# A change to a kernel

A Trainium2 kernel in Tile. Each change is traced through the code before it is run; then its result is given, and at the end why.

## The inputs

From the reference program:

~~~python
D_MODEL = 1024
BATCH = 1
SEQ = 256
DEPTH = 2
HEAD_DIM = 64
ROPE_THETA = 500000.0
ROT_DIM = HEAD_DIM // 4
BLOCK = 128
EPS = 1e-6
NEG = -1e30
DILATED_PATTERNS = ((128, 1), (512, 4), (2048, 16))
A_HEADS_PER_GROUP = 4
A_HEADS = A_HEADS_PER_GROUP * len(DILATED_PATTERNS)
A_WIDTH = A_HEADS * HEAD_DIM
A_OUT = A_HEADS_PER_GROUP * HEAD_DIM
B_HEADS = 4
B_QK_WIDTH = B_HEADS * 2 * HEAD_DIM
B_V_DIM = 2 * HEAD_DIM
B_V_WIDTH = B_HEADS * B_V_DIM
POOL_WINDOWS = (2, 4, 8, 16)
C_GROUPS = len(POOL_WINDOWS)
C_GROUP_DIM = 128
C_WIDTH = C_GROUPS * C_GROUP_DIM
N_BRANCH = 3
OFF_QA = 0
OFF_KA = OFF_QA + A_WIDTH
OFF_VA = OFF_KA + A_WIDTH
OFF_QB = OFF_VA + A_WIDTH
OFF_KB = OFF_QB + B_QK_WIDTH
OFF_VB = OFF_KB + B_QK_WIDTH
OFF_C = OFF_VB + B_V_WIDTH
OFF_G = OFF_C + C_WIDTH
IN_COLS = OFF_G + N_BRANCH * D_MODEL
D_FF = 3584
N_EXPERTS = 8
TOP_K = 2
N_DENSE = (DEPTH + 1) // 2
N_MOE = DEPTH // 2
kernel_name = "hybrid_dilated_diff_pool_moe_block"
~~~

The reference program's inputs, by name, type and shape:

~~~text
x: float32 [1, 256, 1024]
positions: int32 [1, 256]
norm1_g: float32 [2, 1024]
w_in: float32 [2, 1024, 7424]
b_gate: float32 [2, 3, 1024]
diff_lambda: float32 [2, 4, 64]
diff_subln_g: float32 [2, 128]
pool_w: float32 [2, 4, 128, 128]
pool_scale: float32 [2, 512]
w_proj_a: float32 [2, 256, 1024]
w_proj_b: float32 [2, 512, 1024]
w_proj_c: float32 [2, 512, 1024]
w_out: float32 [2, 1024, 1024]
norm2_g: float32 [2, 1024]
ffn_w_gate: float32 [1, 1024, 3584]
ffn_w_up: float32 [1, 1024, 3584]
ffn_w_down: float32 [1, 3584, 1024]
moe_router: float32 [1, 1024, 8]
moe_w_gate: float32 [1, 8, 1024, 3584]
moe_w_up: float32 [1, 8, 1024, 3584]
moe_w_down: float32 [1, 8, 3584, 1024]
final_norm_g: float32 [1024]
~~~

## The kernel

This version passes the check below. Parts that the changes do not touch are left out, as marked.

~~~python
import math
from contextlib import ExitStack, nullcontext
import numpy as np
import concourse.bass as bass
import concourse.tile as tile
from concourse import mybir
from concourse._compat import with_exitstack
F32 = mybir.dt.float32
F32R = mybir.dt.float32r
BF16 = mybir.dt.bfloat16
I32 = mybir.dt.int32
AF = mybir.ActivationFunctionType
OP = mybir.AluOpType
AX = mybir.AxisListType
T, DM, DEPTH, HD = 256, 1024, 2, 64
NT, KD = T // 128, DM // 128
EPS, NEG = 1e-6, -1e30
AH = 12
OFF_QA, OFF_KA, OFF_VA, OFF_QB, OFF_KB, OFF_VB, OFF_C, OFF_G = 0, 768, 1536, 2304, 2816, 3328, 3840, 4352
DFF, NE = 3584, 8
NBF = DFF // 512
BLOCKS = ((0, 1024), (1024, 1024), (2048, 1024), (3072, 512))
POOL_WINDOWS = (2, 4, 8, 16)
DIL = ((128, 1), (512, 4), (2048, 16))
SCALE = HD ** -0.5
PI = math.pi
def _constants():
    parts, off = [], {}
    def put(name, a):
        off[name] = (sum(p.shape[1] for p in parts), a.shape[1])
        parts.append(np.ascontiguousarray(a, dtype=np.float32))
# ... lines 32 to 44 left out
        cnt = np.minimum(t + 1, w).astype(np.float32)
        b = np.where((s <= t) & (s > t - w), np.float32(1) / cnt, np.float32(0)) - (s == t)
        put(f"band{g}", np.concatenate([b[:128], b[128:, 128:]], axis=1))
    put("iota", np.tile(np.arange(1, 129), (128, 1)))
    put("tri", i[:, None] < i[None, :])
    put("num", np.tile(np.arange(NE), (128, 1)))
    put("pow", np.tile(2.0 ** np.arange(NE), (128, 1)))
    put("low", np.tile((np.arange(NE)[None, :] < np.arange(NE)[:, None]).reshape(1, -1), (128, 1)))
    put("inv", np.tile(500000.0 ** (-np.arange(0, 16, 2) / 16.0), (128, 1)))
    return np.concatenate(parts, axis=1), off
def _two_pi_parts(n, bits):
    parts, rest = [], 2 * PI
    for _ in range(n):
        e = math.floor(math.log2(rest)) - bits + 1
        c = math.floor(rest / 2.0 ** e) * 2.0 ** e
        parts.append(c)
        rest -= c
    return parts + [rest]
class Cols:
    def __init__(self, pieces, per):
        self.pieces, self.per = pieces, per
    def at(self, k, i, n=128):
        return [a[:, k % self.per, i * n:(i + 1) * n] for a in self.pieces[k // self.per]]
    def dest(self, k, n, i):
        return [a[:, k % self.per:k % self.per + n, i * 128:(i + 1) * 128] for a in self.pieces[k // self.per]]
@with_exitstack
def trunk(ctx: ExitStack, tc: tile.TileContext, coff, cst, x, positions, norm1_g, w_in, b_gate, diff_lambda,
# ... lines 72 to 75 left out
    ACT, DVE, TEN = mybir.EngineType.Activation, mybir.EngineType.DVE, mybir.EngineType.PE
    V, S, G, PE = nc.vector, nc.scalar, nc.gpsimd, nc.tensor
    WARM = (4, 7, 3, 8)
    RA, RB, WA, WB, LROPE, LC, TAB, LBT = 3, 3, 1, 2, 2, 2, 2, 1
    CAPS = {"tmp": 4, "P": 6, "PT": 3, "A": 2, "B": 2}
    AHEAD, AHEAD2 = 4, 3
    NRAW, NRAW2, NRAW3, NPAIR = 3, 5, 2, 3
    cp = ctx.enter_context(tc.tile_pool(name="const", bufs=1))
    wp = ctx.enter_context(tc.tile_pool(name="weights", bufs=1))
    sp = ctx.enter_context(tc.tile_pool(name="state", bufs=1))
    pp_cm = [tc.tile_pool(name="psum", bufs=4, space=bass.MemoryType.PSUM)]
    pp = [pp_cm[0].__enter__()]
    ctx.enter_context(tc.manual_schedule())
    def acc():
        return pp[0].tile([128, 512], F32, tag="acc", name="acc")
    def tmp():
        return pp[0].tile([128, 512], F32, tag="tmp", name="tmp")
    def gu():
        return pp[0].tile([128, 1024], F32, tag="gu", name="gu", bufs=2)
    plan, halves = [], []
    def by_tiles(src):
        return src.rearrange("(k p) c -> p k c", p=128)
    def by_rows(src):
        return src.rearrange("(p k) c -> p k c", p=128)
    def use_views(views, fn, wide=False, expert=None, source=None):
        plan.append(("w", [len(raws)], fn))
        raws.append(views)
        experts.append(expert)
        sources.append(source)
        n = sum(v.shape[1] * v.shape[2] for v in views)
        step = n if wide else 1024
        halves.extend((len(raws) - 1, o, step) for o in range(0, n, step))
        first.append(len(halves) - n // step)
    def use(src, fn):
        use_views([by_tiles(src)], fn)
    def use_group(srcs, fn):
        ids = []
        for s in srcs:
            use(s, None)
            ids += plan.pop()[1]
        plan.append(("g", ids, fn))
    def do(fn, *a):
        plan.append(("f", fn, a))
    raws, first, experts, sources = [], [], [], []
    raw_t, conv_t = {}, {}
    st = {"dma": 0, "conv": 0, "hi": 0, "rate": 2, "half": 0}
    rings = []
    def pump(limit=1 << 30):
        while st["dma"] < min(len(raws), limit):
            u = st["dma"]
            ring = next((q for q in rings if q[3] < q[2]), None)
            if ring is None:
                return
            ring[3] += 1
            r = ring[0].tile([128, 2048], F32, tag=ring[1], name=ring[1], bufs=ring[2])
            o = 0
            for v in sources[u]() if sources[u] else raws[u]:
                nk, c = v.shape[1], v.shape[2]
                rk = r[:, o:o + nk * c].rearrange("p (k c) -> p k c", k=nk)
                for a, b in ((0, 2), (2, 4)) if limit == 1 else ((0, nk),):
                    nc.sync.dma_start(rk[:, a:b], v[:, a:b])
                o += nk * c
            raw_t[u] = (r, ring)
            st["dma"] += 1
    def let_go(u):
        ring = raw_t.pop(u)[1]
        if ring[1] == "hTl":
            rings.remove(ring)
        ring[3] -= 1
        pump()
    def unless_few(engine, e):
        if e is None or "few" not in R:
            return nullcontext()
        return tc.If((R["few"][engine] & (1 << e)) == 0)
    def converted(tag):
        return wp.tile([128, 2048], F32R, tag=tag, name=tag, bufs=NPAIR)
    def convert_hi(upto):
        while st["hi"] < min(upto, len(halves)):
            u, o, n = halves[st["hi"]]
            if o == 0:
                st["wh"] = converted("wh")
            hi = st["wh"][:, o:o + n]
            with unless_few(ACT, experts[u]):
                S.activation(hi, raw_t[u][0][:, o:o + n], AF.Copy)
            conv_t[st["hi"]] = hi
            st["hi"] += 1
    def convert(upto):
        while st["conv"] < min(upto, len(halves)):
            j = st["conv"]
            u, o, n = halves[j]
            c = raws[u][0].shape[2]
            convert_hi(j + 1)
            hi = conv_t[j]
            if o == 0:
                st["wl"] = converted("wl")
            lo = st["wl"][:, o:o + n]
            raw = raw_t[u][0][:, o:o + n]
            with unless_few(DVE, experts[u]):
                V.tensor_tensor(lo, raw, hi.bitcast(F32), op=OP.subtract)
            conv_t[j] = [t.rearrange("p (k c) -> p k c", c=c) for t in (hi, lo, raw)[:2 if experts[u] is None else 3]]
            st["conv"] += 1
            if experts[u] is None and (j + 1 == len(halves) or halves[j + 1][0] != u):
                let_go(u)
    bg = []
    def ready(lag=1, when=None, **holds):
        return lag, when, holds
    def add_bg(name, gen, prio=5):
        it = [name, gen, prio, 0, None, {}, {}]
        bg.append(it)
        bg.sort(key=lambda t: t[2])
        advance(it)
    def advance(it):
        it[5] = it[6]
        try:
            lag, when, holds = next(it[1]) or ready()
            it[3], it[4], it[6] = st["half"] + lag, when, holds
        except StopIteration:
            bg.remove(it)
    def allowed(it, rush=False):
        if it[4] is not None and not it[4]() or not rush and it[3] > st["half"]:
            return False
        return all(n + sum(o[5].get(k, 0) for o in bg if o is not it) <= CAPS[k] for k, n in it[6].items())
    def step_bg():
        st["half"] += 1
        n = st["rate"]
        for it in list(bg):
            if n and allowed(it):
                advance(it)
                n -= 1
    def pending(pre):
        return any(it[0].startswith(pre) for it in bg)
    def finish_bg(name=""):
        while pending(name):
            it = next((it for it in bg if it[0].startswith(name) and allowed(it, True)), None)
            if it is None:
                it = next(it for it in bg if allowed(it, True))
            advance(it)
            st["half"] += 1
    def ahead(j):
        return AHEAD if halves[j][2] == 1024 else AHEAD2
    def run_plan():
        for op in plan:
            if op[0] == "f":
                op[1](*op[2])
                continue
            js = [j for u in op[1] for j in range(first[u], first[u + 1] if u + 1 < len(first) else len(halves))]
            if op[0] == "w":
                for h, j in enumerate(js):
                    convert(j + ahead(j))
                    op[2](h, *conv_t.pop(j))
                    if experts[halves[j][0]] is not None:
                        let_go(halves[j][0])
                    step_bg()
            else:
                def get(n):
                    convert(js[n] + 1)
                    return conv_t[js[n]]
                op[2](get, js[0])
                for j in js:
                    conv_t.pop(j)
                step_bg()
        for q in (plan, halves, raws, first, experts, sources):
            q.clear()
        st.update(dma=0, conv=0, hi=0)
    def mm3(ps, xh, xl, wh, wl, start, stop):
        PE.matmul(ps, xh, wl, start=start, stop=False)
        PE.matmul(ps, xh, wh, start=False, stop=False)
        PE.matmul(ps, xl, wh, start=False, stop=stop)
    def split(hi, lo, src, scale=None):
        split_hi(hi, src, scale)
        split_lo(hi, lo, src, scale)
    def split_hi(hi, src, scale):
        S.activation(hi, src, AF.Copy, scale=1.0 if scale is None else scale)
    def split_lo(hi, lo, src, scale):
        if scale is None:
            V.tensor_tensor(lo, src, hi.bitcast(F32), op=OP.subtract)
        else:
            V.scalar_tensor_tensor(lo, src, scale, hi.bitcast(F32), op0=OP.mult, op1=OP.subtract)
    def const(name, lo=0, hi=None):
        o, n = coff[name]
        return cst[:, o + lo:o + (n if hi is None else hi)]
    def load_const(name, pool=None):
        t = (pool or cp).tile([128, coff[name][1]], F32, tag=name, name=name)
        nc.sync.dma_start(t, const(name))
        return t
    xt = [sp.tile([128, DM], F32, tag=f"x{i}", name=f"x{i}") for i in range(NT)]
    def bcast(src, n, tag, bufs=1, pool=None):
        t = (pool or sp).tile([128, n], F32, tag=tag, name=tag, bufs=bufs)
        nc.sync.dma_start(t, bass.AP(tensor=src.tensor, offset=src.offset, ap=[[0, 128], [1, n]]))
        return t
    def gain(src):
        return bcast(src, DM, "gain")
    junk = cp.tile([128, 256], BF16, tag="junk", name="junk")
    V.memset(junk, 0.0)
    def warm(n):
        p = tmp()
        for _ in range(2 * n):
            PE.matmul(p[:, :256], junk[:, :128], junk, start=True, stop=True)
    def small(n, name, dt=F32, bufs=2):
        return sp.tile([128, n], dt, tag=name, name=name, bufs=bufs)
    def rsqrt(ssq, n, mean, mul=1.0, step=lambda: None):
        v = small(n, f"rv{n}")
        V.tensor_scalar(v, ssq[:, 0:n], -0.5 / mean, -0.5 * EPS, op0=OP.mult, op1=OP.add)
        step()
        r = small(n, f"rr{n}")
        V.tensor_scalar(r.bitcast(I32), v.bitcast(I32), -0.5, float(0x5f3759df - 2 ** 30 - 2 ** 22), op0=OP.mult, op1=OP.add)
        step()
        a = small(n, f"ra{n}")
        for it in range(3):
            V.tensor_tensor(a, r, r, op=OP.mult)
            step()
            V.tensor_tensor(a, a, v, op=OP.mult)
            step()
            V.scalar_tensor_tensor(r, a, 1.5, r, op0=OP.add, op1=OP.mult)
            step()
        if mul != 1.0:
            V.tensor_scalar(r, r, mul, None, op0=OP.mult)
        return r
    def columns(src, name):
        t = small(KD, name, bufs=1)
        nc.sync.dma_start(t, src.rearrange("(k p) -> p k", p=128))
        return [t[:, k:k + 1] for k in range(KD)]
    def gained(i, n):
        if n == 0:
            st["y", i] = sp.tile([128, DM], F32, tag="nat", name="nat", bufs=2)
        c = slice(n * 512, (n + 1) * 512)
        V.tensor_tensor(st["y", i][:, c], xt[i][:, c], st["gb"][:, c], op=OP.mult)
    def add(i, n, ps):
        c = slice(n * 512, (n + 1) * 512)
        V.tensor_tensor(xt[i][:, c], xt[i][:, c], ps[n][i], op=OP.add)
    def squares(i, n):
        if (i, n) == (0, 0):
            st["ssq"] = small(2 * NT, "ssq")
            st["sq"] = tmp()
        S.activation(st["sq"], xt[i][:, n * 512:(n + 1) * 512], AF.Square,
                     accum_out=st["ssq"][:, n * 2 + i:n * 2 + i + 1])
    def inv_rms(step=lambda: None):
        q = st["ssq"]
        V.tensor_tensor(q[:, 0:2], q[:, 0:2], q[:, 2:4], op=OP.add)
        step()
        st["r"] = rsqrt(q, NT, DM, step=step)
    def of(r, i):
        return r[:, i:i + 1]
    def transposed(y, i, dst, k0, scale=None, bank=tmp):
        p = bank()
        for k in range(4):
# ... lines 322 to 332 left out
    def new_hT():
        return Cols([[sp.tile([128, KD, T], F32R, tag=t, name=t) for t in ("hTh", "hTl")]], KD)
    def pieces(pool, tag, bufs, n):
        return Cols([[pool.tile([128, 2, T], F32R, tag=tag, name="cols", bufs=bufs) for _ in range(2)]
                     for _ in range(n // 2)], 2)
    def begin_T(i, bank=tmp, halves=(0, 1), raw=False, scale=None):
        if i == 0:
            st["hT"] = st["new"]()
        for h in halves:
            transposed((xt[i] if raw else st["y", i])[:, h * 512:(h + 1) * 512], i, st["hT"], h * 4, scale, bank)
# ... lines 343 to 375 left out
    def table(func):
        t = small(1, "table")
        S.activation(t, junk[:, 0:1], func)
    def first_group(ps, bank, start=False, func=None):
        def mm(i, hs, k, last=False):
            group_mm(ps[i], st["hT"], hs, k * 2, i, k == 0, last)
# ... lines 382 to 415 left out
    def group_mm(ps, hT, hs, k0, i, start, stop):
        k = k0
        nk = sum(h[0].shape[1] for h in hs)
        for hi, lo in hs:
            for kk in range(hi.shape[1]):
                xh, xl = hT.at(k, i)
                mm3(ps, xh, xl, hi[:, kk], lo[:, kk], start and k == k0, stop and k == k0 + nk - 1)
                k += 1
    trig = {}
    def rope_tables():
# ... lines 426 to 428 left out
        a = cp.tile([128, NT, 8], F32, tag="ang", name="ang")
# ... lines 430 to 432 left out
        n = cp.tile([128, NT, 8], F32, tag="angn", name="angn")
        ni = cp.tile([128, NT, 8], I32, tag="angi", name="angi")
# ... lines 435 to 447 left out
        for nm, sc in (("sin", 1.0), ("half", 0.5)):
            trig[nm] = cp.tile([128, NT, 8], F32, tag=nm, name=nm)
            S.activation(trig[nm], a, AF.Sin, scale=sc)
        yield True
        c = cp.tile([128, NT, 8], F32, tag="cos", name="cos")
# ... lines 453 to 456 left out
    def rest(gen):
        yield ready(TAB)
        for pause in gen:
            if pause:
                yield ready()
    def rope(z):
        for i in range(NT):
# ... lines 464 to 467 left out
            t = [mpa.tile([128, 8, 8], F32, tag=f"rt{j}", name=f"rt{j}") for j in range(4)]
# ... lines 469 to 474 left out
    def mixer(l):
        L = {}
        lam_init = 0.8 - 0.6 * math.exp(-0.3 * l)
        def mt(shape, tag, bufs=1, dt=F32):
            return (mp if tag in ("qk", "gate") else mpa).tile(shape, dt, tag=tag, name=tag, bufs=bufs)
# ... lines 480 to 508 left out
            def half(h, hi, lo):
                if h == 0:
                    state["ps"] = [acc(), acc()]
                hT = L["hT"]
                nk = hi.shape[1]
                k0 = state.get("k", 0)
                state["k"] = k0 + nk
                for i in range(NT):
                    group_mm(state["ps"][i][:, :n], hT, [(hi, lo)], k0, i, k0 == 0, k0 + nk == KD)
            def fn(h, hi, lo):
                if "n" not in state:
                    half(0, hi, lo)
                else:
                    half(1, hi, lo)
                state["n"] = 1
                if state["k"] == KD:
                    evac([p[:, :n] for p in state["ps"]])
            if c == 0:
                ps = [None, None]
                def start():
                    ps[:] = [acc(), acc()]
# ... lines 530 to 536 left out
        def to_sbuf(dst, ps):
            for i, (d, p) in enumerate(zip(dst, ps)):
                S.activation(d, p, AF.Copy, scale=of(L["r"], i))
        def ev_qk(key, nb):
            def f(ps):
                if L.get("rope", 0) >= 2:
                    finish_bg(f"rope{L['rope'] - 2}")
                z = mt([128, NT, 512], "zq", 2)
                to_sbuf([z[:, 0], z[:, 1]], ps)
                add_bg(f"rope{L.get('rope', 0)}", rope_T(key, nb, z), 1)
                L["rope"] = L.get("rope", 0) + 1
            return f
# ... lines 549 to 564 left out
        def ev_nat(key, w, c0=0):
            def f(ps):
                if key not in L:
                    if key == "zc":
                        finish_bg("rope3")
                    L[key] = mt([128, NT, w], "zq", 2) if key == "zc" else mt([128, NT, w], key)
                n = ps[0].shape[1]
                to_sbuf([L[key][:, i, c0:c0 + n] for i in range(NT)], ps)
            return f
        def scores(qt, kt, par):
            r = slice(par * 64, par * 64 + 64)
            p = tmp()
            PE.matmul(p[:, 0:128], qt[r, 0:128], kt[r, 0:128], start=True, stop=True)
            PE.matmul(p[:, 128:384], qt[r, 128:256], kt[r, 0:256], start=True, stop=True)
            return p
        def mask_max(p, mask, m0, m1):
            P = mt([128, 384], "P", 6)
            for a, b, m in ((0, 128, m0), (128, 384, m1)):
                V.tensor_tensor_reduce(P[:, a:b], p[:, a:b], mask[:, a:b], 1.0, -3.0e38,
                                       op0=OP.add, op1=OP.max, accum_out=m)
            return P
        def exps(P, nm, ls):
            for (a, b), n_, s_ in zip(((0, 128), (128, 384)), nm, ls):
                S.activation(P[:, a:b], P[:, a:b], AF.Exp, bias=n_, scale=SCALE, accum_out=s_)
        def transpose3(P):
            p = tmp()
            for j in range(3):
                PE.transpose(p[:, j * 128:(j + 1) * 128], P[:, j * 128:(j + 1) * 128], ident)
            return p
        def evac3(p):
            t = mt([128, 384], "PT", 3)
            S.activation(t, p[:, :384], AF.Copy)
            return t
        def attn_a(h):
# ... lines 599 to 609 left out
            P = [mask_max(ps[g], masks[g], m[:, g:g + 1], m[:, 3 + g:4 + g]) for g in range(3)]
            m3 = m.rearrange("p (i g) -> p i g", g=3)
            M = small(2, "aM")
# ... lines 613 to 653 left out
        def attn_a_tail():
            yield ready(1, lambda: not any(pending(f"A{h}") for h in range(4)), tmp=1)
            L["outA"] = pieces(mp, "qk", 10, 2)
            p = tmp()
            for k in range(2):
                for i in range(NT):
                    PE.transpose(p[:, k * 256 + i * 128:k * 256 + (i + 1) * 128],
                                 L["oa"][:, i, k * 128:(k + 1) * 128], ident)
            yield ready()
            split(*L["outA"].pieces[0], p.rearrange("p (k t) -> p k t", k=2))
# ... lines 664 to 694 left out
        def attn_b(h):
# ... lines 696 to 704 left out
            P = [mask_max(ps[c], masks[3], m[:, 2 * c:2 * c + 1], m[:, 2 * c + 1:2 * c + 2]) for c in range(2)]
# ... lines 706 to 757 left out
        def bias_load(n, g):
            L["bias", n, g] = bcast(b_gate[l, g, n * 512:(n + 1) * 512], 512, "bias", 2, pool=mp)
        def ev_gate(n, g):
            def f(ps):
                for i in range(NT):
                    t = mt([128, 512], "gate", 12)
                    V.scalar_tensor_tensor(t, ps[i], of(L["r"], i), L["bias", n, g], op0=OP.mult, op1=OP.add)
                    S.activation(t, t, AF.Tanh, scale=0.5)
                    L["gate", n, g, i] = t
            return f
        def proj(n, g, w, key, alloc, mid=None):
            state = {"k": 0}
            nk = w.shape[1] // 128
            def fn(h, hi, lo):
# ... lines 772 to 783 left out
                for i in range(NT):
                    t = L["gate", n, g, i]
                    if g == 2:
                        if n == 0:
                            L["mix", i] = sp.tile([128, DM], F32, tag="nat", name="nat", bufs=2)
# ... lines 789 to 795 left out
        def mixT(n):
            if n == 0:
                L["mT"] = new_hT()
            for i in range(NT):
                transposed(L["mix", i][:, n * 512:(n + 1) * 512], i, L["mT"], n * 4, 0.5)
# ... lines 801 to 811 left out
        def start_a():
            for h in range(4):
                add_bg(f"A{h}", attn_a(h), 3)
            add_bg("Atail", attn_a_tail(), 3)
            st["rate"] = RA
        def start_b():
            for h in range(4):
                add_bg(f"B{h}", attn_b(h), 4)
            add_bg("Btail", attn_b_tail(), 4)
            st["rate"] = RB
# ... lines 822 to 828 left out
        order = [(n, g) for n in range(2) for g in (2, 0, 1)]
# ... lines 830 to 848 left out
        W = {}
        def out_fn(kk, n):
            def fn(h, hi, lo):
                if kk == 0 and h == 0:
                    W[n] = [acc(), acc()]
                for i in range(NT):
                    group_mm(W[n][i], L["mT"], [(hi, lo)], kk * 4 + h * 2, i, kk == 0 and h == 0, False)
            return fn
# ... lines 857 to 863 left out
        def mm(i, n, hs):
            group_mm(Wp[n][i], L["mT"], hs[2 * n:2 * n + 2], 4, i, False, True)
        use_group([ws[512:1024, n * 512:(n + 1) * 512] for n in range(2)], last_group(Wp, mm, l == DEPTH - 1))
    def ffn(wg, wu, wd):
        F = {}
        def gate_up(key, w, b, mid=None):
            state = {"k": 0}
            def fn(h, hi, lo):
                if state["k"] == 0:
                    bank = acc if key == "g" and b == 1 else tmp
                    F[key] = [bank(), bank()]
                k0 = state["k"]
                for i in range(NT):
                    group_mm(F[key][i], st["hT"], [(hi, lo)], k0, i, k0 == 0, k0 + 2 == KD)
                state["k"] += 2
            for kk in range(2):
                use(w[kk * 512:(kk + 1) * 512, b * 512:(b + 1) * 512], fn)
                if kk == 0 and mid is not None:
                    do(*mid)
        def act(b):
            F["a"] = []
            for i in range(NT):
                s = mp.tile([128, 512], F32, tag="gate", name="gate", bufs=12)
                S.activation(s, F["g"][i], AF.Silu, scale=of(st["r"], i))
                a = mp.tile([128, 512], F32, tag="gate", name="gate", bufs=12)
                V.scalar_tensor_tensor(a, F["u"][i], of(st["r"], i), s, op0=OP.mult, op1=OP.mult)
                F["a"].append(a)
        def aT(b):
            F["aT", b] = pieces(mp, "gate", 12, 4)
            for i in range(NT):
                transposed(F["a"][i], i, F["aT", b], 0)
        def down(b, mid=None):
            for n in range(2):
                if n and mid is not None:
                    do(*mid)
                def fn(h, hi, lo, n=n):
                    if b == 0 and h == 0:
                        F["y", n] = [acc(), acc()]
                    for i in range(NT):
                        group_mm(F["y", n][i], F["aT", b], [(hi, lo)], h * 2, i, b == 0 and h == 0, False)
                use(wd[b * 512:(b + 1) * 512, n * 512:(n + 1) * 512], fn)
        gs = [None, None]
        def start():
            F["g"] = [tmp(), tmp()]
            gs[:] = F["g"]
        do(start)
        use_group([wg[kk * 512:(kk + 1) * 512, 0:512] for kk in range(2)], first_group(gs, acc, func=AF.Silu))
        for b in range(NBF):
            if b == 1:
                do(lambda: st.update(gb=gain(norm1_g[1])))
            if b:
                gate_up("g", wg, b, (aT, b - 1))
            gate_up("u", wu, b)
            do(act, b)
            if b:
                down(b - 1, (aT, b) if b == NBF - 1 else None)
        b = NBF - 1
        Y = [None, None]
        do(lambda: Y.__setitem__(slice(0, 2), [F["y", 0], F["y", 1]]))
        do(lambda: st.update(new=new_hT))
        def mm(i, n, hs):
            group_mm(Y[n][i], F["aT", b], hs[2 * n:2 * n + 2], 0, i, False, True)
        use_group([wd[b * 512:(b + 1) * 512, n * 512:(n + 1) * 512] for n in range(2)], last_group(Y, mm))
    def router_loads():
        R["wr"] = small(KD * NE, "wr", bufs=1)
        nc.sync.dma_start(R["wr"].rearrange("p (k e) -> p k e", e=NE), moe_router[0].rearrange("(k p) e -> p k e", p=128))
        R["g"] = columns(norm2_g[1], "gT")
        R["tri"] = load_const("tri", mpa)
        for n in ("low", "iota", "pow", "num"):
            R[n] = load_const(n)
    def router_consts():
        R["r"] = cp.tile([128, KD, 2, NE], F32R, tag="rr", name="rr")
        w = R["wr"].rearrange("p (k e) -> p k e", e=NE)
        for k in range(KD):
            V.tensor_scalar(w[:, k], w[:, k], R["g"][k], None, op0=OP.mult)
        split(R["r"][:, :, 0], R["r"][:, :, 1], w)
        tri = cp.tile([128, 128], BF16, tag="trib", name="trib")
        V.tensor_copy(tri, R["tri"])
        R["tri"] = tri
        R["one"] = cp.tile([128, 128], BF16, tag="oneb", name="oneb")
        V.memset(R["one"], 1.0)
    def open_ring():
        mpa_cm.__exit__(None, None, None)
        E["cm1"] = tc.tile_pool(name="ring", bufs=1, side="right")
        rings.append([E["cm1"].__enter__(), "raw2", NRAW2, 0])
        pump()
    def open_moe():
        mp_cm.__exit__(None, None, None)
        E["cm"] = tc.tile_pool(name="moe", bufs=1)
        E["p"] = E["cm"].__enter__()
        hT = Cols([[E["p"].tile([128, KD, T], F32R, tag="raw3", name="h2T", bufs=NRAW3) for _ in range(2)]], KD)
        st["new"] = lambda: hT
        E["ring"] = [E["p"], "raw3", NRAW3, 2]
        rings.append(E["ring"])
        pump()
    def route(j0):
        low, trib, oneb = R["low"], R["tri"], R["one"]
        selb = ep.tile([128, NT, NE], BF16, tag="selb", name="selb")
        gate = ep.tile([128, NT, NE], F32, tag="gates", name="gates")
        posm = ep.tile([128, NT, NE], F32, tag="posm", name="posm")
        sel, lg, rank = (ep.tile([128, NT, NE], F32, tag=n, name=n) for n in ("sel", "lg", "rank"))
        lgp = tmp()
        def logits(i):
            for k in range(KD):
                for j, x in enumerate(st["hT"].at(k, i)):
                    PE.matmul(lgp[:, i * 16:i * 16 + 16], x, R["r"][:, k].rearrange("p a e -> p (a e)"),
                              start=k == 0 and j == 0, stop=k == KD - 1 and j == 1)
        def top2():
            p = lgp[:, :NT * 16].rearrange("p (i a e) -> p i a e", i=NT, a=2)
# ... lines 973 to 978 left out
            gt = ep.tile([128, NT, NE, NE], F32, tag="P0", name="gt")
            ge = ep.tile([128, NT, NE, NE], F32, tag="P1", name="ge")
# ... lines 981 to 1001 left out
        for _ in chain:
# ... lines 1003 to 1010 left out
        warm(WARM[2])
        convert_hi(j0 + NPAIR - 1)
        V.scalar_tensor_tensor(posm.rearrange("p i e -> p (i e)"), pos_p[:, :NT * NE], 1.0,
                               sel.rearrange("p i e -> p (i e)"), op0=OP.add, op1=OP.mult)
        R["h"] = [st["y", i] for i in range(NT)]
        R["gate"], R["posm"], R["lg"], R["sel"], R["r"] = gate, posm, lg, sel, st["r"]
        R["nS"] = ep.tile([128, NE], F32, tag="nS", name="nS")
        R["cnts"] = ep.tile([128, NE], F32, tag="cnts", name="cnts")
        V.tensor_scalar(R["nS"], cnt_p[:, 0:NE], 64.5, -1.0, op0=OP.is_lt, op1=OP.mult)
        V.tensor_copy(R["cnts"], cnt_p[:, 0:NE])
    def scale_h():
        for i in range(NT):
            for n in range(2):
                y = R["h"][i][:, n * 512:(n + 1) * 512]
                S.activation(y, y, AF.Copy, scale=of(R["r"], i))
                yield
    def count():
        mx = small(1, "cmax", bufs=1)
        V.tensor_reduce(mx, R["cnts"], axis=AX.X, op=OP.max)
        R["cnt"] = small(1, "cnti", I32, bufs=1)
        V.tensor_copy(R["cnt"], mx)
    def order():
        few = small(NE, "ofew", bufs=1)
        V.tensor_scalar(few, R["nS"], -1.0, None, op0=OP.mult)
        t = ep.tile([128, NE, NE], F32, tag="PT", name="ord")
        key, p = small(NE, "okey", bufs=1), small(NE, "oplace", bufs=1)
        def rows(v):
            return v[:, None, :].to_broadcast([128, NE, NE])
        def cols(v):
            return v[:, :, None].to_broadcast([128, NE, NE])
        V.tensor_tensor(t, rows(few), cols(few), op=OP.is_equal)
        V.tensor_tensor(t, t, R["low"].rearrange("p (a b) -> p a b", a=NE), op=OP.mult)
        V.tensor_reduce(key, t, axis=AX.X, op=OP.add)
        V.tensor_scalar(p, few, few[:, 0:1], 0.5, op0=OP.not_equal, op1=OP.mult)
        V.tensor_tensor(key, key, p, op=OP.add)
        V.tensor_tensor(t, rows(key), cols(key), op=OP.is_lt)
        V.tensor_reduce(p, t, axis=AX.X, op=OP.add)
        per = R["per"] = ep.tile([128, NE, NE], F32, tag="per", name="per")
        V.tensor_tensor(per, rows(p), cols(R["num"]), op=OP.is_equal)
        def placed(name, v):
            d = small(NE, name, bufs=1)
            V.tensor_tensor(t, per, rows(v), op=OP.mult)
            V.tensor_reduce(d, t, axis=AX.X, op=OP.add)
            return d
        few = placed("fews", few)
        V.memset(few[:, NE - 1:NE], 0.0)
        w = small(NE, "sw", bufs=1)
        V.tensor_tensor(w, few, R["pow"], op=OP.mult)
        m = small(1, "sm", bufs=1)
        V.tensor_reduce(m, w, axis=AX.X, op=OP.add)
        R["mask"] = small(1, "si", I32, bufs=1)
        V.tensor_copy(R["mask"], m)
        R["fews"] = few
        R["nums"] = small(NE, "ids", I32, bufs=1)
        V.tensor_copy(R["nums"], placed("idf", R["num"]))
    def by_place():
        posm = ep.tile([128, NT, NE], F32, tag="poss", name="poss")
        t = ep.tile([128, NE, NE], F32, tag="PT", name="ord")
        for i in range(NT):
            V.tensor_tensor(t, R["per"], R["posm"][:, i, None, :].to_broadcast([128, NE, NE]), op=OP.mult)
            V.tensor_reduce(posm[:, i], t, axis=AX.X, op=OP.add)
        R["posm"] = posm
        R["posu"] = ep.tile([128, NT, NE], F32, tag="posu", name="posu")
        for i in range(NT):
            V.scalar_tensor_tensor(R["posu"][:, i], R["fews"], 64.0, posm[:, i], op0=OP.mult, op1=OP.add)
    def flags():
        R["few"] = {n: nc.values_load_multi_w_load_instructions(R["mask"][0:1, :], engines=(n,), min_val=0, max_val=255)[1][0]
                    for n in (ACT, DVE, TEN)}
    def names():
        R["idx"] = nc.values_load_multi_w_load_instructions(R["nums"][0:1, :], engines=(mybir.EngineType.SP,), min_val=0,
                                                            max_val=NE - 1)[1]
    def gates():
        lg, sel, gate, r = R["lg"], R["sel"], R["gate"], R["r"]
        m = small(NT, "gm")
        V.tensor_reduce(m, lg, axis=AX.X, op=OP.max)
        V.scalar_tensor_tensor(m, m, -1.0, r[:, 0:NT], op0=OP.mult, op1=OP.mult)
        yield
        ex = small(NT * NE, "gex").rearrange("p (i e) -> p i e", i=NT)
        for i in range(NT):
            S.activation(ex[:, i], lg[:, i], AF.Exp, bias=of(m, i), scale=of(r, i))
        table(AF.Silu)
        yield
        V.tensor_tensor(ex, ex, sel, op=OP.mult)
        d = small(NT, "gd")
        V.tensor_reduce(d, ex, axis=AX.X, op=OP.add)
        V.reciprocal(d, d)
        V.tensor_tensor(ex, ex, d[:, :, None].to_broadcast([128, NT, NE]), op=OP.mult)
        t = ep.tile([128, NE, NE], F32, tag="PT", name="ord")
        for i in range(NT):
            V.tensor_tensor(t, R["per"], ex[:, i, None, :].to_broadcast([128, NE, NE]), op=OP.mult)
            V.tensor_reduce(gate[:, i], t, axis=AX.X, op=OP.add)
    def open_psum():
        pp_cm[0].__exit__(None, None, None)
        pp_cm[0] = tc.tile_pool(name="psum2", bufs=2, space=bass.MemoryType.PSUM, reuse_waits="tile")
        pp[0] = pp_cm[0].__enter__()
        CAPS["tmp"] = 2
    def moe(base, wg, wu, wd):
        def few(e, engine=TEN):
            if base or e == NE - 1:
                yield False
                return
            with tc.If((R["few"][engine] & (1 << e)) == 0) as c:
                yield False
            with c.Else():
                yield True
        def one_hot(e, r=None):
            X = R.setdefault(e, {})
            X["P"] = [ep.tile([128, 128], F32, tag=f"P{i}", name=f"P{i}") for i in range(NT)]
            for i in range(NT):
                args = (None, OP.is_equal) if r is None else (of(r, i), OP.is_equal, OP.mult)
                V.tensor_scalar(X["P"][i], R["iota"], R["posm"][:, i, e:e + 1], *args)
        def one_hot2(e):
            X = R[e]
            X["Q"] = [ep.tile([128, 128], F32, tag=f"Q{i}", name=f"Q{i}") for i in range(NT)]
            for i in range(NT):
                for h, pos in enumerate((R["posm"], R["posm"] if base else R["posu"])):
                    V.tensor_scalar(X["Q"][i][:, h * 64:h * 64 + 64], R["iota"][:, h * 64:h * 64 + 64],
                                    pos[:, i, e:e + 1], None, OP.is_equal)
        def gather(e, middle=None):
            X = R[e]
            pool, tag, tagx = (sp, "hTh", "gain") if e % 2 == 0 else (ep, "xg", "xf")
            xg = pool.tile([128, 2, KD, 128], F32R, tag=tag, name="xg", bufs=1)
            x = None if base or e == NE - 1 else pool.tile([128, KD, 128], F32, tag=tagx, name="xf", bufs=1)
            X["xg"] = [xg[:, 0], xg[:, 1], x]
            for q in range(2):
                if q and middle:
                    middle()
                p = tmp()
                for k in range(4):
                    kk = q * 4 + k
                    for i in range(NT):
                        PE.matmul(p[:, k * 128:(k + 1) * 128], R["h"][i][:, kk * 128:(kk + 1) * 128], X["P"][i],
                                  start=i == 0, stop=i == NT - 1)
                c = slice(q * 4, q * 4 + 4)
                parts(e, *(t if t is None else t[:, c] for t in X["xg"]), p.rearrange("p (k s) -> p k s", k=4))
        def parts(e, hi, lo, x, src):
            if "few" not in R:
                split_hi(hi, src, None)
                S.activation(x, src, AF.Copy)
                split_lo(hi, lo, src, None)
                return
            for f in few(e, ACT):
                S.activation(x if f else hi, src, AF.Copy)
            for f in few(e, DVE):
                if not f:
                    split_lo(hi, lo, src, None)
        def slots2(e):
            yield ready(1, lambda: not pending("gates"), tmp=1)
            X = R[e]
            p = tmp()
            for i in range(NT):
                PE.transpose(p[:, i * 128:(i + 1) * 128], X["Q"][i], ident)
            for i in range(NT):
                PE.matmul(p[:, T:T + 1], X["Q"][i], R["gate"][:, i, e:e + 1], start=i == 0, stop=i == NT - 1)
            X["PT"] = ep.tile([128, T], F32R, tag="PT", name="PT")
            S.activation(X["PT"], p[:, :T], AF.Copy)
            X["sg"] = small(1, "slotg")
            V.tensor_copy(X["sg"], p[:, T:T + 1])
        def products(e, ps, x, k0, hi, lo, raw, cols, start, stop, g, at=None):
            nk, n = hi.shape[1], cols.stop - cols.start
            for f in few(e):
                for kk in range(nk):
                    k = k0 + kk
                    fst, lst = start and kk == 0, stop and kk == nk - 1
                    if not f:
                        for o in range(0, n, 512):
                            w = slice(o, o + 512)
                            mm3(ps[:, cols.start + o:cols.start + o + 512], x[0][:, k], x[1][:, k], hi[:, kk, w], lo[:, kk, w],
                                fst, lst)
# ... lines 1180 to 1186 left out
        def from_expert(view, w, e, fn):
            return (view(w[e]), fn, True, None if base or e == NE - 1 else e,
                    (lambda: view(w[R["idx"][e]])) if e or base else None)
        def gate_up(e, key, w, b, after):
            c0, n = BLOCKS[b]
            rows = 2048 * 128 // n
            nu = DM // rows
            for u in range(nu):
                def fn(h, hi, lo, raw=None, u=u):
                    if u == 0:
                        R[e][key] = gu()
                    products(e, R[e][key][:, 0:n], R[e]["xg"], u * rows // 128, hi, lo, raw, slice(0, n), u == 0, u == nu - 1, n // 2)
                use_views(*from_expert(lambda m, u=u: [by_tiles(m[u * rows:(u + 1) * rows, c0:c0 + n])], w, e, fn))
                for f in after.get(u, ()):
                    do(*f)
        def silu(e, b):
            X, n = R[e], BLOCKS[b][1]
            X["s"] = ep.tile([128, 1024], F32, tag="s", name="s", bufs=1)
            for f in few(e, ACT):
                c = slice(0, n // 2 if f else n)
                S.activation(X["s"][:, c], X["g"][:, c], AF.Silu)
        def times_up(e, b):
            X, n = R[e], BLOCKS[b][1]
            for f in few(e, DVE):
                c = slice(0, n // 2 if f else n)
                V.tensor_tensor(X["s"][:, c], X["s"][:, c], X["u"][:, c], op=OP.mult)
        def aT(e, b):
            X, n = R[e], BLOCKS[b][1]
            if (e, b) == seq[-1]:
                t = sp.tile([128, 2, 8, 128], F32R, tag="hTh", name="aT")
                x = None
            else:
                t = ep.tile([128, 2, 8, 128], F32R, tag="aT", name="aT", bufs=1)
                x = ep.tile([128, 4, 128], F32, tag="af", name="af", bufs=1)
            X["aT", b] = [t[:, 0], t[:, 1], x]
            rows = X["s"].rearrange("p (u q k) -> p u k q", k=2, q=128)
            for q in range(0, n // 128, 4):
                p = tmp()
                m = 0 if q else n // 256
                for f in few(e):
                    for k in range(m if f else 4):
                        PE.transpose(p[:, k * 128:(k + 1) * 128], rows[:, (q + k) // 2, (q + k) % 2], ident)
                src = p.rearrange("p (k s) -> p k s", k=4)
                for f in few(e, ACT):
                    if not f:
                        split_hi(t[:, 0, q:q + 4], src, None)
                    elif m:
                        S.activation(x[:, 0:m], src[:, 0:m], AF.Copy)
                for f in few(e, DVE):
                    if not f:
                        split_lo(t[:, 0, q:q + 4], t[:, 1, q:q + 4], src, None)
        def down(e, b, after):
# ... lines 1239 to 1241 left out
            for u in range(nu):
                def fn(h, hi, lo, raw=None, u=u):
                    X = R[e]
                    if b % 2 == 0 and u == 0:
                        X["y"] = pp[0].tile([128, 1024], F32, tag="y", name="y", bufs=1)
                    end = b % 2 == 1
                    m = n // 256
                    def at(k):
                        return k % m, k // m * 64
                    if last:
                        products(e, X["y"], X["aT", b], 0, hi, lo, raw, slice(u * 512, u * 512 + 512), False, True, 512, at)
                    else:
                        products(e, X["y"], X["aT", b], u * 2, hi, lo, raw, slice(0, 1024), b % 2 == 0 and u == 0,
                                 end and u == nu - 1, 512, at)
                if last:
                    use_views(*from_expert(lambda m, u=u: [by_rows(m[c0 + q * 256:c0 + q * 256 + 256, u * 512:u * 512 + 512])
# ... lines 1258 to 1262 left out
        def scale(e, n):
            X = R[e]
            if n == 0:
                X["ys"] = sp.tile([128, 2, 2, 512], F32R, tag="hTl", name="ys")
            y = X["part"][:, n * 512:n * 512 + 512]
            for f in few(e, DVE) if n else (False,):
                if not f:
                    V.tensor_tensor(y, y, X["y"][:, n * 512:n * 512 + 512], op=OP.add)
            for f in few(e, ACT) if n else (False,):
                if not f:
                    split_hi(X["ys"][:, 0, n], y, X["sg"])
            for f in few(e, DVE) if n else (False,):
                if not f:
                    split_lo(X["ys"][:, 0, n], X["ys"][:, 1, n], y, X["sg"])
        def part(e):
            X = R[e]
            X["part"] = ep.tile([128, 1024], F32, tag="part", name="part", bufs=2)
            for n in range(2):
                yield
                c = slice(n * 512, n * 512 + 512)
                for f in few(e, ACT) if n else (False,):
                    if not f:
                        S.activation(X["part"][:, c], X["y"][:, c], AF.Copy)
        def scatter(e, n, i):
            X = R[e]
            p = tmp()
            t = slice(i * 128, (i + 1) * 128)
            for f in few(e):
                if not f:
                    each = [(slice(0, 128), n, slice(0, 512))]
                else:
                    each = [(slice(n * 64, n * 64 + 64), 0, slice(0, 512))]
                for r, m, c in each:
                    for j in range(2):
                        PE.matmul(p[:, c], X["PT"][r, t], X["ys"][r, j, m, 0:c.stop - c.start], start=j == 0, stop=j == 1)
            return p
        def add_rows(n, i, p):
            V.tensor_tensor(xt[i][:, n * 512:(n + 1) * 512], xt[i][:, n * 512:(n + 1) * 512], p, op=OP.add)
        def combine(e):
            for n in range(2):
                scale(e, n)
                yield
            for n in range(2):
                for i in range(NT):
                    yield
                    add_rows(n, i, scatter(e, n, i))
        def last(e):
            ps = [scatter(e, 0, i) for i in range(NT)]
            scale(e, 1)
            for i in range(NT):
                add_rows(0, i, ps[i])
            for i in range(NT):
                add_rows(1, i, scatter(e, 1, i))
        seq = [(2 * p + q, 2 * h + b) for p in range(NE // 2) for h in range(2) for q in range(2) for b in range(2)]
        here = len(halves)
        if base:
            do(lambda: V.tensor_scalar(R["posm"], R["posm"], float(-base), None, op0=OP.add))
        do(lambda: one_hot(0, R["r"] if base == 0 else None))
        if base == 0:
            do(open_psum)
            do(lambda: convert(here + NPAIR - 1))
            do(order)
        do(gather, 0, flags if base == 0 else None)
        if base == 0:
            do(by_place)
            do(names)
            do(lambda: convert(here + NPAIR))
            do(lambda: add_bg("gates", gates()))
            do(lambda: add_bg("h2", scale_h(), 4))
            do(count)
        for j, (e, b) in enumerate(seq):
            n = BLOCKS[b][1]
            nu = n // 256
            e0, b0 = seq[j - 1] if j else (None, None)
            new = seq[j + 1][0] if j + 1 < len(seq) and seq[j + 1][1] == 0 else None
            gate_up(e, "g", wg, b, {1: [(aT, e0, b0)]} if j else {})
            gate_up(e, "u", wu, b, {0: [(silu, e, b)]})
            if b == 2:
                do(one_hot2, e)
            slots = (lambda e=e: add_bg("slots", slots2(e)),)
            if (e % 2, b) == (0, 3):
                do(*slots)
            if j == len(seq) - 4 and base == 0:
                do(lambda: st.update(gb=gain(final_norm_g)))
            if new is not None:
                if j == 1:
                    do(finish_bg)
                do(one_hot, new)
            if j:
                after = {0: [(times_up, e, b)], 1: []}
                if new is not None:
                    after[1].append((gather, new))
                if j == len(seq) - 1:
# ... lines 1356 to 1362 left out
                if b0 == 3:
                    do(finish_bg, "slots")
                    do(lambda e0=e0: add_bg(f"S{e0}", combine(e0)))
                elif j > 1 and seq[j - 2][1] == 3:
                    do(finish_bg)
                if (e % 2, b) == (1, 3) and j < len(seq) - 1:
                    do(*slots)
            else:
                do(times_up, e, b)
        e = NE - 1
        down(*seq[-1], {0: [(scale, e, 0)]})
        do(last, e)
    mp_cm = tc.tile_pool(name="mix", bufs=1)
    mp = mp_cm.__enter__()
    mpa_cm = tc.tile_pool(name="attn", bufs=1, side="right")
    mpa = mpa_cm.__enter__()
    masks = []
    for g in range(4):
        masks.append(mpa.tile([128, 384], F32, tag=f"mask{g}", name=f"mask{g}"))
    R, E = {}, {}
    class Late:
        def __getattr__(self, n):
            return getattr(E["p"], n)
    ep = Late()
    def begin():
        table(AF.Copy)
        warm(WARM[0])
        st.update(new=new_hT)
        begin_T(0, raw=True, scale=g_cols)
        convert(1)
        warm(WARM[3])
    do(begin)
# ... lines 1395 to 1399 left out
    rings.append([wp, "raw", NRAW, 0])
    nc.sync.dma_start(xt[0], x[0, 0:128])
    ident = load_const("ident")
    g_cols = columns(norm1_g[0], "gT")
    pump(1)
    nc.sync.dma_start(xt[1], x[0, 128:256])
    inv = load_const("inv")
    posi = cp.tile([128, NT], I32, tag="posi", name="posi")
    for i in range(NT):
        nc.sync.dma_start(posi[:, i:i + 1], positions[0, i * 128:(i + 1) * 128].rearrange("(p o) -> p o", o=1))
    pump()
    run_plan()
    most = nc.values_load(R["cnt"][0:1, 0:1], min_val=0, max_val=T)
    with tc.If(most > 128):
        moe(128, moe_w_gate[0], moe_w_up[0], moe_w_down[0])
        pump()
        run_plan()
    ssq = small(2 * NT, "fssq", bufs=1)
    junk2 = tmp()
    ys = [sp.tile([128, DM], F32, tag="nat", name="nat", bufs=2) for _ in range(NT)]
    for n in range(2):
        c = slice(n * 512, (n + 1) * 512)
        G.tensor_tensor(ys[1][:, c], xt[1][:, c], st["gb"][:, c], op=OP.mult)
    for n in range(2):
        c = slice(n * 512, (n + 1) * 512)
        S.activation(ys[0][:, c], xt[0][:, c], AF.Square, accum_out=ssq[:, n * 2:n * 2 + 1])
        V.tensor_tensor_reduce(junk2, xt[1][:, c], xt[1][:, c], 1.0, 0.0, op0=OP.mult, op1=OP.add,
                               accum_out=ssq[:, n * 2 + 1:n * 2 + 2])
    V.tensor_tensor(ssq[:, 0:2], ssq[:, 0:2], ssq[:, 2:4], op=OP.add)
    r = rsqrt(ssq, NT, DM)
    for n in range(2):
        c = slice(n * 512, (n + 1) * 512)
        V.scalar_tensor_tensor(ys[0][:, c], xt[0][:, c], r[:, 0:1], st["gb"][:, c], op0=OP.mult, op1=OP.mult)
        S.activation(ys[1][:, c], ys[1][:, c], AF.Copy, scale=r[:, 1:2])
        for i in range(NT):
            nc.sync.dma_start(out[0, i * 128:(i + 1) * 128, c], ys[i][:, c])
    pp_cm[0].__exit__(None, None, None)
    E["cm1"].__exit__(None, None, None)
    E["cm"].__exit__(None, None, None)
_INS = ["x", "positions", "norm1_g", "w_in", "b_gate", "diff_lambda", "diff_subln_g", "pool_w", "pool_scale",
        "w_proj_a", "w_proj_b", "w_proj_c", "w_out", "norm2_g", "ffn_w_gate", "ffn_w_up", "ffn_w_down",
        "moe_router", "moe_w_gate", "moe_w_up", "moe_w_down", "final_norm_g"]
def kernel(**inputs):
    import concourse.bacc as bacc
    from concourse.bass_utils import run_bass_kernel_spmd
    nc = bacc.Bacc("TRN2", target_bir_lowering=False, num_devices=1)
    arrays, args = {}, []
    cst, coff = _constants()
    for name in _INS:
        a = np.ascontiguousarray(inputs[name])
        arrays[f"in_{name}"] = a
        args.append(nc.dram_tensor(f"in_{name}", a.shape, mybir.dt.from_np(a.dtype), kind="ExternalInput").ap())
    arrays["in_const"] = cst
    c = nc.dram_tensor("in_const", cst.shape, mybir.dt.from_np(cst.dtype), kind="ExternalInput").ap()
    args.append(nc.dram_tensor("out_x", (1, T, DM), F32, kind="ExternalOutput").ap())
    with tile.TileContext(nc) as tc:
        trunk(tc, coff, c, *args)
    r = run_bass_kernel_spmd(nc, [arrays], core_ids=[0])
    return r.results[0]["out_x"]
~~~

## The check

Each version is built for the chip and then run in the instruction-level simulator with its race detector on. The run must end, and the outputs must be finite and agree with the reference within bounds. A version can fail by a data race, a semaphore race, a deadlock, NaN or inf, wrong values, a read of memory that it has not written, or a refusal by the build. The simulator fills memory that was never written with NaN and refuses most reads of bytes that still belong to an earlier tile. Tile gives a tile its slot at its first write; tiles of one tag take their slots in the order in which the code first writes them, while other ready work may be reordered; a deadlock over slots is found when the kernel is built.

## Change 1, to the kernel above

~~~diff
--- before.py
+++ after.py
@@ -1309,10 +1309,16 @@
         def last(e):
             ps = [scatter(e, 0, i) for i in range(NT)]
             scale(e, 1)
+            R["ssq"] = small(2 * NT, "fssq", bufs=1)
+            def square(n, i):
+                S.activation(R[e]["s"][:, 0:512], xt[i][:, n * 512:(n + 1) * 512], AF.Square,
+                             accum_out=R["ssq"][:, n * 2 + i:n * 2 + i + 1])
             for i in range(NT):
                 add_rows(0, i, ps[i])
+                square(0, i)
             for i in range(NT):
                 add_rows(1, i, scatter(e, 1, i))
+                square(1, i)
         seq = [(2 * p + q, 2 * h + b) for p in range(NE // 2) for h in range(2) for q in range(2) for b in range(2)]
         here = len(halves)
         if base:
@@ -1339,6 +1345,8 @@
             gate_up(e, "u", wu, b, {0: [(silu, e, b)]})
             if b == 2:
                 do(one_hot2, e)
+            if (e, b, base) == (2, 2, 0):
+                do(lambda: R.update(most=nc.values_load(R["cnt"][0:1, 0:1], min_val=0, max_val=T)))
             slots = (lambda e=e: add_bg("slots", slots2(e)),)
             if (e % 2, b) == (0, 3):
                 do(*slots)
@@ -1409,30 +1417,27 @@
         nc.sync.dma_start(posi[:, i:i + 1], positions[0, i * 128:(i + 1) * 128].rearrange("(p o) -> p o", o=1))
     pump()
     run_plan()
-    most = nc.values_load(R["cnt"][0:1, 0:1], min_val=0, max_val=T)
-    with tc.If(most > 128):
+    def finish():
+        ssq = R["ssq"]
+        ys = [sp.tile([128, DM], F32, tag="nat", name="nat", bufs=2) for _ in range(NT)]
+        for n in range(2):
+            c = slice(n * 512, (n + 1) * 512)
+            G.tensor_tensor(ys[1][:, c], xt[1][:, c], st["gb"][:, c], op=OP.mult)
+        V.tensor_tensor(ssq[:, 0:2], ssq[:, 0:2], ssq[:, 2:4], op=OP.add)
+        r = rsqrt(ssq, NT, DM)
+        for n in range(2):
+            c = slice(n * 512, (n + 1) * 512)
+            V.scalar_tensor_tensor(ys[0][:, c], xt[0][:, c], r[:, 0:1], st["gb"][:, c], op0=OP.mult, op1=OP.mult)
+            S.activation(ys[1][:, c], ys[1][:, c], AF.Copy, scale=r[:, 1:2])
+            for i in range(NT):
+                nc.sync.dma_start(out[0, i * 128:(i + 1) * 128, c], ys[i][:, c])
+    with tc.If(R["most"] <= 128) as c:
+        finish()
+    with c.Else():
         moe(128, moe_w_gate[0], moe_w_up[0], moe_w_down[0])
         pump()
         run_plan()
-    ssq = small(2 * NT, "fssq", bufs=1)
-    junk2 = tmp()
-    ys = [sp.tile([128, DM], F32, tag="nat", name="nat", bufs=2) for _ in range(NT)]
-    for n in range(2):
-        c = slice(n * 512, (n + 1) * 512)
-        G.tensor_tensor(ys[1][:, c], xt[1][:, c], st["gb"][:, c], op=OP.mult)
-    for n in range(2):
-        c = slice(n * 512, (n + 1) * 512)
-        S.activation(ys[0][:, c], xt[0][:, c], AF.Square, accum_out=ssq[:, n * 2:n * 2 + 1])
-        V.tensor_tensor_reduce(junk2, xt[1][:, c], xt[1][:, c], 1.0, 0.0, op0=OP.mult, op1=OP.add,
-                               accum_out=ssq[:, n * 2 + 1:n * 2 + 2])
-    V.tensor_tensor(ssq[:, 0:2], ssq[:, 0:2], ssq[:, 2:4], op=OP.add)
-    r = rsqrt(ssq, NT, DM)
-    for n in range(2):
-        c = slice(n * 512, (n + 1) * 512)
-        V.scalar_tensor_tensor(ys[0][:, c], xt[0][:, c], r[:, 0:1], st["gb"][:, c], op0=OP.mult, op1=OP.mult)
-        S.activation(ys[1][:, c], ys[1][:, c], AF.Copy, scale=r[:, 1:2])
-        for i in range(NT):
-            nc.sync.dma_start(out[0, i * 128:(i + 1) * 128, c], ys[i][:, c])
+        finish()
     pp_cm[0].__exit__(None, None, None)
     E["cm1"].__exit__(None, None, None)
     E["cm"].__exit__(None, None, None)
~~~

### Trace

1. The hunks.
- Hunk 1, `last(e)`: allocates `R["ssq"]` (tag `fssq`, [128,4] fp32, pool `sp`, bufs=1). Adds four ScalarE Squares that read `xt[i]`, write `R[e]["s"][:, 0:512]` (tag `s`, pool `ep`, bufs=1) and accumulate into column `n*2+i`.
- Hunk 2: the `values_load` of `R["cnt"]` moves into the plan at `(e, b, base) == (2, 2, 0)`, stored as `R["most"]`.
- Hunk 3: the tail becomes `finish()`, traced once in the If arm and once after `moe(128, ...)` in the Else arm. The tail Squares, the `tensor_tensor_reduce` and `junk2 = tmp()` are removed. Tags touched: `nat` (bufs=2), `fssq`, `rv2`, `rr2`, `ra2`; also `st["gb"]` and `out`.

2. Which `s` tile does `square` write? `last` runs with `e = NE - 1 = 7`. `seq` ends (6,2),(6,3),(7,2),(7,3), so the last `silu(e, b)` is `silu(7, 3)`, and `R[7]["s"]` is the newest tile of tag `s`. No later `s` tile is allocated within that pass, so the handle is live. The call of `aT` for j = 31 lies in lines 1356 to 1362, which are left out. The Square is a write after read on one tile, which Tile tracks. Shapes are [128,512] fp32 in and out, both SBUF, legal for ScalarE.

3. Are the sums right? Trips: `add_rows(0,0)` then `square(0,0)` into column 0; `add_rows(0,1)` then `square(0,1)` into column 1; `add_rows(1,0)` then `square(1,0)` into column 2; `add_rows(1,1)` then `square(1,1)` into column 3. The removed code put tile 0 at `n*2` and tile 1 at `n*2+1`, the same layout. `ssq[:, 0:2] += ssq[:, 2:4]` gives one total per tile i. Each Square follows the last add into its 512 columns in the code, so it reads final values, provided no earlier `combine` is still pending. The last one, `S6`, is added when `b0 == 3` at j = 30. At j = 31, `b0 = 2` and `seq[29][1] == 3`, so `do(finish_bg)` drains it before `last`. All four columns are written before `finish` reads them.

4. Neighbours on ScalarE. Before `square(0,0)` stands `split_hi(X["ys"][:, 0, 1], y, X["sg"])` from `scale(e, 1)`; for e = 7 `few` yields False with no If. After `square(1,1)` comes the Copy on `ys[1]`. The Trainium skill, "ScalarE: Activation LUTs", warns that a function missing from the active set gives wrong values without a fault, and says the back end places a load before each activation that needs one. The four Squares write the same `s[:, 0:512]` in turn; these are writes after writes on one tile, ordered by Tile, and the values are never read.

5. Is `R["cnt"]` written before the moved load? `do(count)` is planned before the `seq` loop, and (2,2) is j = 12 (p = 1, h = 1, q = 0, b = 0: 8 + 4 + 0). So `V.tensor_copy(R["cnt"], mx)` is traced first. Tag `cnti` has one tile only. The `do` is a plan entry of kind "f", run outside any `few` If. With base = 128 the tuple never matches, so `R["most"]` is set once. The register stays live through 19 more `seq` trips beside `R["few"]` (one each on ACT, DVE, PE) and the eight `R["idx"]` values on SP. That is one more live value per engine. The Trainium skill does not say how many registers an engine has, so this stays a small open risk of refusal.

6. The condition. `most > 128` ran the second pass before; now `most <= 128` skips it, and the Else arm covers 129 to 256. The two are complementary. `c` is bound to the If object at trunk level, while `c = slice(...)` inside `finish` is local to that function, so `c.Else()` still finds the If object, and it directly follows its If.

7. Tag `nat`, bufs=2, across the arms. `R["h"] = [st["y", i] for i in range(NT)]` holds the two `nat` tiles made by `gained`; call them h0 and h1. They occupy both slots. In the passing code the order was: first pass reads h, the If body reads h in `gather`, then `ys` is allocated. Both h tiles were dead before `ys` needed a slot.

8. The new trace order is different. The If arm's `finish()` allocates ysA0 and ysA1 under `nat`. Their first writes are `G.tensor_tensor(ys[1][:, c], ...)` and `V.scalar_tensor_tensor(ys[0][:, c], ...)`. The Else arm, traced afterwards, runs `do(gather, 0, ...)` and `gather(new)` for experts 1 to 7, each with `PE.matmul(..., R["h"][i][:, kk * 128:(kk + 1) * 128], X["P"][i], ...)`. So h0 and h1 have readers after the If arm in trace order. A tile is released after all of its accessors, and the last accessor of h is now `gather(7)` in the Else arm. Can ysA1 get a slot at its first write? Both slots belong to h0 and h1. Their release follows instructions of the Else arm, and each arm is scheduled as a discrete unit, the If arm first. At run time only one arm executes, so the sharing would be harmless, but slots are given out at build time for both arms. No printed line releases h early, gives `ys` another tag, or raises `bufs`. Four tiles need two slots, in a cycle: ysA1 waits for the release of h, which waits for the Else arm, which follows the If arm.

9. Remaining tags for the same pattern. `fssq`: the first tile's last reader is `rsqrt` in the If arm, and the second tile is first written in the Else arm's `last`; that order is satisfiable. `rv2`, `rr2` and `ra2` have bufs=2. The older `rr2` tile `R["r"]` is read by `one_hot(0, ...)`, `gates` and `scale_h` only when base = 0, so it is dead by then. `s`: tile (7,3) of the first pass is last touched before the If. `st["gb"]` is tag `gain`, read in both arms; for base = 128, `x = None`, so no new `gain` tile is allocated over it. `out` is written in both arms, of which one runs.

10. Removed block. Dropping `junk2` takes away one `tmp` tile and its slot wait, which eases PSUM. The removed write-after-write between the Square into `ys[0]` and the final product goes with the Square itself. The reads of `xt` in `finish` still depend on `add_rows` through the `xt` tiles. SBUF does not grow, since `fssq` existed before.

11. Weighing. Values, column indices and the moved load trace clean. The one fault followed to its end is step 8: `ys` in the If arm asks for `nat` slots held by `R["h"]`, which the Else arm still reads. It depends on neither data nor schedule and is met at build, ahead of anything in simulation. The register pressure of step 5 is only possible and ranks below. The forecast would fail if Tile treats the two arms as separate lifetimes, which the printed lines do not show. The expected result is a deadlock over slots found when the kernel is built.

Verdict before the run: it deadlocks (chance of passing: 20 in 100).

### Result

The version deadlocked.

~~~text
DeadlockException: Deadlock detected!
Tile nat_18923 (needed by I-18924, InstTensorTensor from kernel.py::1425) is waiting for a slot of tag 'nat' (without tag= or offset=, a tile's tag is its name) of pool 'state' (bufs=2); all of that tag's slots are held by nat_6327, nat_6348.
If the tiles on a line above must be live at the same time, raise bufs= for their tag or give some of them another tag.
  line 1460, in kernel: with tile.TileContext(nc) as tc:
~~~

## Trying a fix

Step 8 found it: nat_18923 is the `ys[1]` first written by `G.tensor_tensor` (I-18924), and nat_6327 and nat_6348 are the `R["h"]` pair. `finish` needs storage without a third `nat` slot; reusing that pair keeps the arm order, on which `R["ssq"]` rests.

~~~diff
--- before.py
+++ after.py
@@ -1420,5 +1420,5 @@
     def finish():
         ssq = R["ssq"]
-        ys = [sp.tile([128, DM], F32, tag="nat", name="nat", bufs=2) for _ in range(NT)]
+        ys = R["h"]
         for n in range(2):
             c = slice(n * 512, (n + 1) * 512)
~~~

No `nat` tile is requested after the pair in `R["h"]`, so the slot cycle is gone and SBUF does not grow. The If arm overwrites the pair only when the Else arm does not run; inside the Else arm the last `gather` precedes `finish`. Shape and dtype match. The risks left are waits on tiles written in one arm and read in the other, and the longer-lived `R["most"]` registers, which the deadlock may have hidden. A pass is more likely than not. Chance of passing: 72 in 100.

The patched version deadlocked.

~~~text
DeadlockException: Deadlock detected!
Tile fssq_26163 (needed by I-26165, InstActivation from kernel.py::1314) is waiting for a slot of tag 'fssq' (without tag= or offset=, a tile's tag is its name) of pool 'state' (bufs=1); all of that tag's slots are held by fssq_18906.
If the tiles on a line above must be live at the same time, raise bufs= for their tag or give some of them another tag.
  line 1460, in kernel: with tile.TileContext(nc) as tc:
~~~

### A second try, on top of the first

The first fault is gone and one that it hid shows. fssq_26163, first written by a Square of line 1314 (I-26165), waits for fssq_18906, the only slot at `bufs=1`. The first pass's `last` made fssq_18906, and the If arm's `finish` reads it; the Else arm's `last` then calls `small(2 * NT, "fssq", bufs=1)` again. Step 9 called that order satisfiable, but a tile made before the If and read in an arm is likely released only after the whole If/Else. The line at fault is the unconditional allocation in `last`. Both passes may use one tile, since all four columns are rewritten by the second pass; this takes no SBUF, unlike a second slot. `rv2`, `rr2` and `ra2` are allocated afresh inside each arm, and `gain` is not allocated again.

~~~diff
--- before.py
+++ after.py
@@ -1310,5 +1310,6 @@
             ps = [scatter(e, 0, i) for i in range(NT)]
             scale(e, 1)
-            R["ssq"] = small(2 * NT, "fssq", bufs=1)
+            if base == 0:
+                R["ssq"] = small(2 * NT, "fssq", bufs=1)
             def square(n, i):
                 S.activation(R[e]["s"][:, 0:512], xt[i][:, n * 512:(n + 1) * 512], AF.Square,
~~~

The Else arm now asks for no `fssq` slot, so that wait cannot arise. Its Squares overwrite columns 0 to 3 with fresh sums, as they did on an unwritten tile, and the If arm's in-place addition has not run on that path. SBUF is unchanged. A further slot wait of the same kind, a cross-arm race or a register refusal could still show, but the printed tags reveal no other, so passing is likelier. Chance of passing: 77 in 100.

The patched version passed the check.

The run confirms both patches together, but not on a chip. They cure the fault for the check: `ys` takes over the `R["h"]` pair and both passes share one `fssq` tile, with the early load, the Squares and both arms kept. The Else arm's last `gather` must stay before `finish`, which overwrites the pair. That release waits for the whole If/Else remains the second try's inference. No run tested the moved load alone.

## Why change 1 failed

Tiles of one tag that are live together need as many slots; the message gives that rule, and the code makes the `nat` tiles live together. The If arm's `finish()` asks for two new ones while `gather`, in the Else arm traced after it, still has to read `R["h"][i]`. Before the change the `ys` lines followed the whole `with tc.If(most > 128):` block, after the last `gather`.

The first try's run showed a second fault. The first pass's `fssq` tile is read in the If arm, and no printed line of the Else arm reads it, yet the Else arm's `last` could not have its slot. The rule that this bears out, inferred from the message and the code, is that a tile written before an If/Else and used in an arm keeps its slot until the whole If/Else is over. Before the change `fssq` was allocated once, after the block.

The deadlock is met at build.

On a chip. The build stops while the instructions are being ordered, so no program exists and nothing reaches a chip.

The trace in hindsight. Step 8 decided the first fault and holds. Step 9 is false for `fssq`: it called the order of the two tiles satisfiable, and the first try's run deadlocked on it. Step 2 rested on left-out lines for `aT` at j = 31, and steps 7 and 8 on left-out calls of `gained`. Step 11's doubt is settled for both tags: the arms do not count as separate lifetimes for a tile written before them. Step 5's risk of refusal did not arise, since the patched version keeps the early load of `R["cnt"]` and passed. It also keeps the Squares in `last`, and its outputs agreed with the reference.

To carry over. When code that allocates tiles moves into an arm of a `tc.If`/`Else`, list for each tag the older tiles that either arm still uses, and count them, as held until the whole If/Else is over, together with the new tiles that are live at one time, against `bufs`.
